# A change to a kernel

A Trainium2 kernel in raw Bass. Each change is traced through the code before it is run; then its result is given, and at the end why.

## The inputs

From the reference program:

~~~python
D_MODEL = 1024
BATCH = 1
SEQ = 1024
DEPTH = 1
EXPAND = 2
D_INNER = EXPAND * D_MODEL
D_CONV = D_INNER // 2
D_RET = D_INNER - D_CONV
RET_HEADS = 4
RET_QK_DIM = 256
RET_V_DIM = D_RET // RET_HEADS
CONV_WIDTH = 31
CHUNK = 128
ROPE_BASE = 10000.0
NORM_EPS = 1e-6
N_IN = 3 * D_CONV + 2 * RET_HEADS * RET_QK_DIM + 2 * D_RET
_first_inputs = first_inputs
_narrow_inputs = first_inputs
CHUNK_2 = 64
D_MIX = D_MODEL
HEAD_DIM = 64
GROUP_W = D_MIX // 4
A_GROUPS = GROUP_W // HEAD_DIM
A_BLOCK = 128
B_HEADS = GROUP_W // HEAD_DIM
B_PREV_CHUNKS = 8
B_BAND = (B_PREV_CHUNKS + 1) * CHUNK_2
REL_CLIP = 128
C_HEADS = GROUP_W // HEAD_DIM
IDX_HEADS = 8
IDX_DIM = 64
TOPK_MAX = 256
Q_BLOCK = 128
T5_BUCKETS = 32
T5_MAX_DIST = 128
N_MEM = 256
M_HEADS = GROUP_W // HEAD_DIM
DEEPNORM_ALPHA = (2 * DEPTH) ** 0.25
DEEPNORM_BETA = (8 * DEPTH) ** -0.25
LN_EPS = 1e-5
D_IN = sum(SPLITS)
_first_inputs_2 = second_inputs
_narrow_inputs_2 = second_inputs
CHUNK_3 = 64
D_FF = 2816
def setup_inputs(seed=0):
    out = dict(first_inputs(seed))
    for name, value in second_inputs(seed + 1).items():
        if name != "x":
            out[name + "_2"] = value
    for name, value in third_inputs(seed + 2).items():
        if name != "x":
            out[name + "_3"] = value
    return out
def setup_inputs(seed=0):
    import zlib
    import numpy as np
    out = dict(_drawn_inputs(seed))
    spreads = {}
    factors = {}
    for name, (base, spread) in spreads.items():
        noise = np.random.default_rng([zlib.crc32(name.encode()), seed]).standard_normal(out[name].shape)
        drawn = base * np.exp(spread * noise) if base else spread * noise
        out[name] = __import__('jax').numpy.asarray(drawn.astype(out[name].dtype))
    for name, factor in factors.items():
        out[name] = (out[name] * factor).astype(out[name].dtype)
    return out
~~~

## The kernel

This version passes the check below. Parts that the changes do not touch are left out, as marked.

~~~python
from contextlib import ExitStack
import numpy as np
import concourse.bass as bass
from concourse import mybir
F32 = mybir.dt.float32
F32R = mybir.dt.float32r
I32 = mybir.dt.int32
ACT = mybir.ActivationFunctionType
ALU = mybir.AluOpType
AXX = mybir.AxisListType.X
P = 128
S = 1024
# ... lines 13 to 26 left out
FT = D_FF // P
LEVELS = 7
POOL_WINDOWS = (2, 4, 8, 16)
# ... lines 30 to 32 left out
COL = {}
# ... lines 34 to 44 left out
        self.eng, self.sem, self.n = eng, sem, 0
# ... lines 46 to 56 left out
def build(nc, a, out):
    top = ExitStack()
    held = []
    def sem(name):
        held.append(nc.alloc_semaphore(name))
        return held[-1]
# ... lines 63 to 66 left out
    def at(kb, name, shape, dt=F32):
        size = 4 * int(np.prod(shape[1:]))
        assert kb * 1024 + size <= 206 * 1024, (name, kb, size)
        return nc.alloc_sbuf_tensor_at(name, shape, dt, offset=17 * 1024 + int(kb * 1024))
    with top:
# ... lines 72 to 100 left out
        ada_mod = [at(kb, f"ada_mod{j}", [P, KT, HALF]) for j, kb in enumerate((52, 68, 85, 101))]
        ada_sum = [at(kb, f"ada_sum{j}", [P, HALF]) for j, kb in enumerate((181, 183, 201, 203))]
# ... lines 103 to 143 left out
        def open_scalar(act):
# ... lines 145 to 164 left out
            for half, tiles in enumerate(((0, 2), (4, 6, 7))):
# ... lines 166 to 305 left out
        def multiply_split(pe, parts, rhs, n, split, done, free, base, evac_base, pairs=(0, 1)):
            with pe.Fori(0, n // len(pairs)) as i:
                for j, pr in enumerate(pairs):
# ... lines 309 to 327 left out
        v_mm, trig_in, rot_step = sem("v_mm"), sem("trig_in"), sem("rot_step")
# ... lines 329 to 331 left out
        csum, sqsum, inv = conv_acc, rot2, rot1
        sq = [qk_st[:, 2, :], qk_st[:, 3, :], sig[:]]
        csum_ok, mu_mm, cent_ok, sq_ok, sqsum_ok, sq_mm, std_ok, inv_ok, scaled_ok, act_ok = (sem("ln_" + x) for x in (
            "csum", "mu", "cent", "sq", "sqsum", "sqmm", "std", "inv", "scaled", "act"))
# ... lines 336 to 424 left out
        def first_tensor(pe):
            for n in range(2, N_JOBS):
                pe.wait_ge(job_lo, n + 1)
                if is_row(n):
                    m = n - V0
                    for t in range(TT):
# ... lines 431 to 436 left out
                        if m % KT == KT - 1:
                            last.then_inc(v_mm, 1)
                    if m % KT == KT - 1:
                        pe.wait_ge(v_mm, (m // KT + 1) * TT)
# ... lines 441 to 466 left out
        def first_scalar(act):
# ... lines 468 to 473 left out
            for n in range(N_JOBS):
# ... lines 475 to 495 left out
                elif n < G0:
                    m = n - V0
                    if m % KT == KT - 1:
                        for t in range(TT):
                            act.wait_ge(v_mm, m // KT * TT + t + 1)
# ... lines 501 to 519 left out
                if n == G0 + 9:
                    act.wait_ge(sq_mm, 1)
                    nc.scalar.activation(inv[:], flat(pair[3]), ACT.Sqrt, bias=eps6[:]).then_inc(std_ok, 1)
# ... lines 523 to 527 left out
        def first_vector(dve):
# ... lines 529 to 563 left out
            def deviation():
                dve.wait_ge(std_ok, 1)
                nc.vector.reciprocal(inv[:], inv[:]).then_inc(inv_ok, 1)
            def scale():
                dve.wait_ge(inv_ok, 1)
                for k in range(KT):
                    nc.vector.tensor_tensor(cT[:, k, :], cT[:, k, :], inv[:], ALU.mult).then_inc(scaled_ok, 1)
# ... lines 571 to 642 left out
        rs = at(205.375, "rs", [P, 4, HEADS])
# ... lines 644 to 741 left out
            def transposes(c):
                pe.wait_ge(on_ok, HEADS * (c + 1))
                if c + 1 < TT - 1:
                    pe.wait_ge(kd_ok, HEADS * (c + 2))
                else:
                    pe.wait_ge(ot_ok, KT * c)
                for j in range(KT):
                    last = nc.tensor.transpose(pair[0][:, j // 4, j % 4 * P:(j % 4 + 1) * P],
                                               onorm[:, j // 2, j % 2 * P:(j % 2 + 1) * P], ident[:])
                last.then_inc(ot_mm, 1)
# ... lines 752 to 781 left out
        def ret_scalar(act):
# ... lines 783 to 801 left out
            for c in range(TT):
# ... lines 803 to 805 left out
                nc.scalar.activation(rs[:, 1, :], rs[:, 0, :], ACT.Sqrt, bias=eps6[:]).then_inc(rstd_ok, 1)
# ... lines 807 to 819 left out
        def ret_vector(dve):
# ... lines 821 to 834 left out
            for c in range(TT):
# ... lines 836 to 843 left out
                chain.then(nc.vector.tensor_tensor(rs[:, 3, :], mv[:, :, 1], dec[:, 0:HEADS], ALU.mult))
                nc.vector.tensor_tensor(rs[:, 0, :], rs[:, 3, :], dec[:, 0:HEADS], ALU.mult).then_inc(var_ok, 1)
# ... lines 846 to 852 left out
                chain.then(nc.vector.reciprocal(rs[:, 2, :], rs[:, 1, :]))
                chain.then(nc.vector.tensor_tensor(rs[:, 2, :], rs[:, 2, :], dec[:, 0:HEADS], ALU.mult))
                if c:
                    dve.wait_ge(ot_mm, c)
                for h in range(HEADS):
                    o = pair[2][:, h // 2, h % 2 * RET_DK:(h % 2 + 1) * RET_DK]
                    nc.vector.tensor_scalar(onorm[:, h, :], o, mv[:, h, 0:1], rs[:, 2, h:h + 1], ALU.subtract,
# ... lines 860 to 885 left out
        def project_out(tag, lhs, w_tile, w_order, w_loads, res_src, xt, tmp, small, g_bc, b_bc, g_src, b_src, dst,
# ... lines 887 to 911 left out
            def run_sync(sp):
                for i, (to, src, _) in enumerate(w_loads):
# ... lines 914 to 927 left out
            def run_tensor(pe, tail=()):
                def transposes(t):
                    pe.wait_ge(h_ok, t + 1)
                    if t > raw_from:
                        pe.wait_ge(raw_ok, t - raw_from)
                    elif t:
                        pe.wait_ge(lo_ok if parts else tr_ok, t)
                    for k in range(KT):
                        last = nc.tensor.transpose(pair[2][:, k // 4, k % 4 * P:(k % 4 + 1) * P],
                                                   xt[:, t % ring, k * P:(k + 1) * P], ident[:])
                    last.then_inc(tr_mm, 1)
# ... lines 939 to 946 left out
                for n, k in enumerate(w_order):
# ... lines 948 to 960 left out
                for t in range(2, TT):
                    pe.wait_ge(res_ok, t - 1)
                    for h in range(2):
                        for n, k in enumerate(w_order):
# ... lines 965 to 1063 left out
        def first_parts(pool, early, own, raw_w, w_parts, raw_x, x_parts, x_ready):
            chain = Count(pool, own)
            ones = ones_col[:].broadcast_to([P, D])
            for i, (raw, (high, low)) in enumerate(zip(raw_w + [raw_x], w_parts + [x_parts])):
# ... lines 1068 to 1076 left out
        xo = [at(kb, f"xo{i}", [P, D]) for i, kb in enumerate((169, 173, 177))]
# ... lines 1078 to 1091 left out
        o1_mm, gate_ok, res_ok, sq_done, rms_ok, rr_ok, rms_x, bn_ok, bnv_ok, sd_ok, cent_ok2, rv_ok, h_ok, tr_mm, tr_ok = (
            sem("o1_" + x) for x in ("mm", "gate", "res", "sq", "rms", "rr", "rmsx", "bn", "var", "sd", "cent", "rv",
                                     "h", "tr", "trok"))
# ... lines 1095 to 1097 left out
        N_STEPS, NEW = len(O_GROUPS) * NK, NK - 2
# ... lines 1099 to 1165 left out
        def out_tensor(pe):
            def transposes(t):
                pe.wait_ge(h_ok, t + 1)
                if t and t < TT - 1:
                    pe.wait_ge(h2_lo_ok, t)
                for k in range(KT):
                    last = nc.tensor.transpose(tr_bank(t, k // 4)[:, k % 4 * P:(k % 4 + 1) * P],
                                               xo[t % 3][:, k * P:(k + 1) * P], ident[:])
                last.then_inc(tr_mm, 1)
            for n in range(N_STEPS):
# ... lines 1176 to 1183 left out
                for j, t in enumerate(O_GROUPS[g]):
# ... lines 1185 to 1220 left out
        def out_scalar(act):
# ... lines 1222 to 1248 left out
            for g, tokens in enumerate(O_GROUPS):
                at0 = NEW * (g + 1)
                highs(at0 + 2)
# ... lines 1252 to 1254 left out
                for j, t in enumerate(tokens):
# ... lines 1256 to 1260 left out
                    if j == 1:
                        highs(at0 + 3)
                act.wait_ge(sq_done, tokens[-1] + 1)
                nc.scalar.activation(sd1, ssq, ACT.Sqrt, bias=eps6[:], scale=1.0 / D).then_inc(rms_ok, 1)
                highs(at0 + 6)
# ... lines 1266 to 1269 left out
                for j, t in enumerate(tokens):
                    highs(at0 + 12 + j)
# ... lines 1272 to 1275 left out
        def out_vector(dve):
# ... lines 1277 to 1317 left out
            for g, tokens in enumerate(O_GROUPS):
                at0 = NEW * (g + 1)
                if g:
                    for j, t in enumerate(O_GROUPS[g - 1]):
                        out_lows(dve, NEW * g + 12 + j)
                        low_part(t)
                out_lows(dve, at0 + 2)
                add(0, tokens[0])
                out_lows(dve, at0 + 2)
                for j, t in enumerate(tokens[1:]):
                    add(j + 1, t)
                out_lows(dve, at0 + 3)
# ... lines 1330 to 1334 left out
                for j, t in enumerate(tokens):
                    normalize(j, t)
                    out_lows(dve, at0 + 4 + j)
                for j, t in enumerate(tokens):
                    center(j, t)
                    if j == 1:
                        out_lows(dve, at0 + 7)
# ... lines 1342 to 1344 left out
                for j, t in enumerate(tokens):
                    finish(j, t)
                    out_lows(dve, at0 + 8 + j)
# ... lines 1348 to 1355 left out
        reached = [at(kb, f"reached{t}", [P, (t + 1) * P], mybir.dt.uint8) for t, kb in ((6, 19.0625), (7, 14.5))]
# ... lines 1357 to 1381 left out
        ch_part_lo = [at(kb, f"ch_lo{i}", [P, KT, P], F32R) for i, kb in enumerate((5, 9, 201))]
        ch_part_hi = [at(kb, f"ch_hi{i}", [P, KT, P], F32R) for i, kb in enumerate((177, 104, 108, 176.5, 180.5))]
# ... lines 1384 to 1388 left out
        corner_set, counts_ok, step_ok, cand_ok, thr_ok, tie_step, reach_ok, sums_ok = (sem("top_" + x) for x in (
            "corner", "counts", "step", "cand", "thr", "tie", "reach", "sums"))
# ... lines 1391 to 1403 left out
        FILL_STEPS, WIDE = 2 * KT + KT * TT, next(n for n, (t, g) in enumerate(logits) if t == 4)
# ... lines 1405 to 1581 left out
        def mix_scalar(act):
# ... lines 1583 to 1595 left out
            def sums(first, end):
                for b in range(first, end):
                    for i, t in enumerate((7, 6)):
# ... lines 1599 to 1613 left out
            for n, (t, g) in enumerate(logits):
# ... lines 1615 to 1652 left out
        def mix_vector(dve):
# ... lines 1654 to 1692 left out
            def count(n, t, least, op):
                w, at0 = (t + 1) * P, (counts_upto(n) if n else 0) + t - 2
                if at0 >= 2:
                    dve.wait_ge(counts_ok, at0 - 1)
# ... lines 1697 to 1699 left out
            for n, o in enumerate(QB):
# ... lines 1701 to 1713 left out
            for n, (t, g) in enumerate(logits):
# ... lines 1715 to 1721 left out
                    dve.wait_ge(acc_ok, n)
                    nc.vector.scalar_tensor_tensor(sc, relu[:, n % 2, 0:w], iws[:, t, g:g + 1], sc, ALU.mult,
                                                   ALU.add).then_inc(acc_ok, 1)
                if n == ROW_LOW_AT:
                    row_low(1, 0)
                for t in range(TT):
                    if n == ROW_PIECE_AT[t]:
                        row_evacuation(1, t)
            dve.wait_ge(acc_ok, len(logits))
            for t in range(2, TT):
                last = nc.vector.memset(choice[0:64, SC_AT[t] + t * P + 64:SC_AT[t] + (t + 1) * P], 0.98 * LOWEST)
            last.then_inc(corner_set, 1)
            dve.wait_ge(corner_set, 1)
            found, room = top_f[:, 0, :], top_f[:, 1, :]
            thr, cand, step = top_i[:, 0, :], top_i[:, 1, :], top_i[:, 2, :]
            for t in range(2, TT):
                count(0, t, 0.0, ALU.is_ge)
            dve.wait_ge(counts_ok, 6)
            nc.vector.tensor_scalar(thr, found, TOPK - 0.5, 1.0, ALU.is_ge, ALU.subtract).then_inc(thr_ok, 1)
            dve.wait_ge(thr_ok, 1)
            nc.vector.tensor_scalar(cand, thr, 1 << 30, None, ALU.bitwise_xor).then_inc(cand_ok, 1)
            for n in range(31):
                bit = 30 - n
                dve.wait_ge(cand_ok, n + 1)
                for t in (7, 6):
                    nc.vector.tensor_scalar(reached[t - 6][:], scores(t), cand[:, t - 2:t - 1].bitcast(F32), None,
                                            ALU.is_ge).then_inc(reach_ok, 1)
                for t in range(2, 6):
                    count(n + 1, t, cand[:, t - 2:t - 1].bitcast(F32), ALU.is_ge)
                dve.wait_ge(counts_ok, counts_upto(n + 2))
                dve.wait_ge(sums_ok, 2 * (n + 1))
                nc.vector.tensor_scalar(step, found, TOPK - 0.5, float(1 << bit), ALU.is_ge, ALU.mult).then_inc(step_ok, 1)
                dve.wait_ge(step_ok, n + 1)
                dve.wait_ge(thr_ok, n + 1)
                if bit:
                    nc.vector.scalar_tensor_tensor(cand, thr, 1 << (bit - 1), step, ALU.bitwise_xor,
                                                   ALU.bitwise_xor).then_inc(cand_ok, 1)
                nc.vector.tensor_tensor(thr, thr, step, ALU.bitwise_xor).then_inc(thr_ok, 1)
                if n == 8:
                    gate_statistics()
                if n == 22:
                    gate_norm()
                if n in (27, 28):
                    gate_product(n - 27)
            dve.wait_ge(thr_ok, 32)
            for t in range(2, TT):
                count(32, t, thr[:, t - 2:t - 1].bitcast(F32), ALU.is_gt)
            dve.wait_ge(counts_ok, counts_upto(32) + 6)
            nc.vector.tensor_scalar(room, found, -1.0, float(TOPK), ALU.mult, ALU.add).then_inc(tie_step, 1)
            for n in range(TIES_AHEAD):
                tie_operation(dve, n)
        def tie_operation(dve, n):
            t, i = 2 + n // 6, n % 6
            sc, x = choice[:, SC_AT[t]:SC_AT[t] + (t + 1) * P], tie[:, 0:(t + 1) * P]
            least, room = top_i[:, 0, t - 2:t - 1].bitcast(F32), top_f[:, 1, t - 2:t - 1]
            dve.wait_ge(tie_step, n + 1)
            if i == 0:
                nc.vector.tensor_scalar(x, sc, least, None, ALU.is_equal).then_inc(tie_step, 1)
            elif i == 1:
                nc.vector.tensor_tensor_scan(out=x, data0=ones_col[:].broadcast_to([P, (t + 1) * P]), data1=x, initial=0.0,
                                             op0=ALU.mult, op1=ALU.add).then_inc(tie_step, 1)
            elif i == 2:
                nc.vector.tensor_scalar(x, x, room, None, ALU.is_le).then_inc(tie_step, 1)
            elif i == 3:
                nc.vector.scalar_tensor_tensor(x, sc, least, x, ALU.is_ge, ALU.mult).then_inc(tie_step, 1)
            elif i == 4:
                nc.vector.scalar_tensor_tensor(sc, sc, least, x, ALU.is_gt, ALU.max).then_inc(tie_step, 1)
            else:
                nc.vector.tensor_scalar(sc, sc, 1.0, -NEG, ALU.subtract, ALU.mult).then_inc(tie_step, 1)
        bias_b = [at(201, "bias_b0", [P, 2, BAND]), at(46, "bias_b1", [P, 2, BAND])]
        T5_NEAR = 4 * P
        t5 = at(84, "t5", [P, HEADS, T5_NEAR])
        t5_far = at(92, "t5_far", [P, HEADS])
        w_o2 = at(116, "w_o2", [P, KT, D])
        w_o2_ahead = [at(kb, f"w_o2_{k}", [P, D]) for k, kb in ((6, 180), (7, 201))]
        w_o2_hi = [at(kb, f"w_o2_hi{k}", [P, D], F32R) for k, kb in enumerate((36, 40, 24, 28, 32, 16, 20, 44))]
        w_o2_lo = at(116, "w_o2_lo", [P, KT, D], F32R)
        x2_first = [at(13 + i, f"x2_first{i}", [P, 2 * P], F32R)[:] for i in range(2)]
        def w_o2_tile(k):
            return w_o2_ahead[k - 6][:] if k >= 6 else w_o2[:, k, :]
# ... lines 1802 to 1808 stand in the diff
        def row_values(name):
            at0 = R2[name][0]
            return lambda kt, h: row2[:, kt, at0 + h * 64:at0 + (h + 1) * 64]
        s_x, pt_x = at(36, "s_x", [P, 4, BAND]), at(5, "pt_x", [P, 4, BAND])
        s_c, pt_c = at(100, "s_c", [P, 4, S]), at(20, "pt_c", [P, 4, S])
        group_m = {"q": chan("mq"), "gate": chan("mg"), "out": 6, "span": lambda t: (0, 2), "bias": None, "mask": None,
                   "keys": lambda h: kmT[64 * (h % 2):64 * (h % 2) + 64, h // 2, :],
                   "v": lambda kt, h: vm[:, kt, h * 64:(h + 1) * 64], "s": s_x, "pt": pt_x}
        group_b = {"q": chan("bq"), "gate": chan("bg"), "out": 2, "span": lambda t: (max(0, t - 4), min(t + 1, 5)),
                   "bias": lambda h, t, w: bias_b[h // 2][:, h % 2, BAND - w:BAND], "mask": lambda t: None,
                   "keys": chan_keys("bk"), "v": row_values("bv"), "s": s_x, "pt": pt_x}
        group_c = {"q": chan("cq"), "gate": chan("cg"), "out": 4, "span": lambda t: (0, t + 1),
                   "bias": lambda h, t, w: t5[:, h, T5_NEAR - min(w, 2 * P if t >= 4 else w):T5_NEAR],
                   "mask": lambda t: choice[:, SC_AT[t]:SC_AT[t] + (t + 1) * P] if t >= 2 else None,
                   "keys": chan_keys("ck"), "v": row_values("cv"), "s": s_c, "pt": pt_c}
        at_items = [(g, t, p) for g in (group_m, group_b, group_c) for t in range(TT) for p in range(2)]
        N_ITEMS, FIRST_B, FIRST_C = len(at_items), 2 * TT, 4 * TT
        def width(n):
            return at_items[n][0]["span"](at_items[n][1])[1] * P
        units = []
        last_unit = []
        for n in range(N_ITEMS):
            tiles = width(n) // P
            for hh in range(2):
                units += [(n, hh, k0, min(4, tiles - k0)) for k0 in range(0, tiles, 4)]
            last_unit.append(len(units))
        units_of = [[u for u in range(len(units)) if units[u][0] == n] for n in range(N_ITEMS)]
        t_bank = [pair[2][:, 0, :], pair[2][:, 1, :]]
        biased = [0]
        for n in range(N_ITEMS):
            biased.append(biased[-1] + (2 if at_items[n][0]["bias"] else 0))
# ... lines 1840 to 1847 stand in the diff
            return pair[3][:, m % 2, 0:P]
        def rep_slot(m):
            return pair[3][:, m % 2, P:2 * P]
        def score_banks(n):
            if width(n) > HALF:
                return (0, 1)
            return (n % 2,)
        def free_when(n):
            users = [m for m in range(n) if set(score_banks(m)) & set(score_banks(n))]
            return users[-1] if users else None
        def score_view(n, hh):
            b = score_banks(n)
            return flat(pair[hh])[:, b[0] * HALF:b[0] * HALF + width(n)]
        def attend_sync(sp):
            sp.wait_ge(ch_mm, N_CH)
            sp.dma_start(bias_b[1][:], a["bias_b"][:, 2:4, :]).then_inc(at_bias[1], 16)
            sp.dma_start(bias_b[0][:], a["bias_b"][:, 0:2, :]).then_inc(at_bias[0], 16)
            sp.wait_ge(a_mixed, 2)
            sp.dma_start(t5[:], a["bias_c"]).then_inc(at_c, 16)
            sp.dma_start(t5_far[:], bcast(a["bias_far"], 0, HEADS)).then_inc(at_c, 16)
            sp.wait_ge(mixed_ok, FIRST_C)
            for k in (0, 1, 6, 7):
                sp.dma_start(w_o2_tile(k), a["w_out2"][:, k, :]).then_inc(wo2_early, 16)
        def attend_tensor(pe):
            def scores(n):
                g, t, p = at_items[n]
                first, _ = g["span"](t)
                before = free_when(n)
                if before is not None:
                    if at_items[before][0]["bias"]:
                        pe.wait_ge(drained, biased[before + 1])
                    else:
                        pe.wait_ge(ex_ok, 2 * before + 2)
                for c0 in range(0, width(n), HALF):
                    w = min(HALF, width(n) - c0)
                    for hh in range(2):
                        r = 64 * hh
                        last = nc.tensor.matmul(pair[hh][:, score_banks(n)[c0 // HALF], 0:w],
                                                chT[g["q"] + p][r:r + 64, t * P:(t + 1) * P],
                                                g["keys"](2 * p + hh)[:, first * P + c0:first * P + c0 + w],
                                                start=True, stop=True)
                        if c0 + w == width(n):
                            last.then_inc(atsc_mm, 1)
            def transposes(n, hh):
                for u in units_of[n]:
                    _, h_, k0, count = units[u]
                    if h_ != hh:
                        continue
                    pe.wait_ge(ex_ok, 2 * n + hh + 1)
                    if u >= 2:
                        pe.wait_ge(pt_ok, u - 1)
                    for k in range(count):
                        last = nc.tensor.transpose(t_bank[u % 2][:, k * P:(k + 1) * P],
                                                   at_items[n][0]["s"][:, n % 2 * 2 + hh, (k0 + k) * P:(k0 + k + 1) * P],
                                                   ident[:])
                    last.then_inc(attr_mm, 1)
            def values(n):
                g, t, p = at_items[n]
                first, tiles = g["span"](t)
                pe.wait_ge(pt_ok, last_unit[n])
                if n >= 2:
                    pe.wait_ge(mixed_ok, n - 1)
                for k in range(tiles):
                    for hh in range(2):
# ... lines 1912 to 1931 stand in the diff
                g, t, p = at_items[n]
                s_ = g["s"][:, n % 2 * 2 + hh, 0:width(n)]
                act.wait_ge(sc_max, 2 * n + hh + 1)
                if g["bias"] is None and n >= 2:
                    act.wait_ge(attr_mm, last_unit[n - 2])
                nc.scalar.activation(s_, s_ if g["bias"] else score_view(n, hh), ACT.Exp,
                                     bias=nmax[:, n % 2 * 2 + hh:n % 2 * 2 + hh + 1],
                                     accum_out=sums[:, n % 4 * 2 + hh:n % 4 * 2 + hh + 1]).then_inc(ex_ok, 1)
            def copies(n, hh):
                for u in units_of[n]:
                    _, h_, k0, count = units[u]
                    if h_ != hh:
# ... lines 1944 to 1950 stand in the diff
                for hh in range(2):
                    if n >= 1:
                        copies(n - 1, hh)
                    if n < N_ITEMS:
                        exponent(n, hh)
        def attend_vector(dve):
            def maxima(n, hh):
                g, t, p = at_items[n]
                w, i = width(n), n % 2 * 2 + hh
                s_, p_, m_ = g["s"][:, i, 0:w], score_view(n, hh), mx[:, i:i + 1]
                dve.wait_ge(atsc_mm, 2 * n + hh + 1)
                if n >= 2:
                    dve.wait_ge(ex_ok, 2 * (n - 2) + hh + 1)
                if g["bias"] is None:
                    nc.vector.tensor_reduce(nmax[:, i:i + 1], p_, op=ALU.max, axis=AXX, negate=True).then_inc(sc_max, 1)
                else:
                    if n >= 2:
                        dve.wait_ge(attr_mm, last_unit[n - 2])
                    bias, mask = g["bias"](2 * p + hh, t, w), g["mask"](t)
                    if mask is None:
                        nc.vector.tensor_tensor_reduce(out=s_, in0=p_, in1=bias, scale=1.0, scalar=LOWEST,
                                                       op0=ALU.add, op1=ALU.max, accum_out=m_).then_inc(maxed, 1)
                        dve.wait_ge(maxed, biased[n] + hh + 1)
                        dve.sem_inc(drained, 1)
                    elif t >= 4:
                        far, near, f_ = slice(0, w - 2 * P), slice(w - 2 * P, w), mx_far[:, i:i + 1]
                        nc.vector.tensor_tensor(s_[:, near], p_[:, near], bias, ALU.add).then_inc(far_max, 1)
                        dve.wait_ge(tie_step, 1 + 6 * (t - 1))
                        nc.vector.tensor_tensor_reduce(out=s_[:, far], in0=p_[:, far], in1=mask[:, far], scale=1.0,
                                                       scalar=LOWEST, op0=ALU.add, op1=ALU.max,
                                                       accum_out=f_).then_inc(far_max, 1)
                        far_count[0] += 2
                        dve.wait_ge(far_max, far_count[0] - 1)
                        nc.vector.tensor_tensor_reduce(out=s_[:, near], in0=s_[:, near], in1=mask[:, near], scale=1.0,
                                                       scalar=LOWEST, op0=ALU.add, op1=ALU.max,
                                                       accum_out=m_).then_inc(maxed, 1)
                        dve.wait_ge(far_max, far_count[0])
                        dve.sem_inc(drained, 1)
                        dve.wait_ge(maxed, biased[n] + hh + 1)
                        nc.vector.tensor_scalar(nmax[:, i:i + 1], m_, f_, -1.0, ALU.max, ALU.mult).then_inc(sc_max, 1)
                        return
                    else:
                        nc.vector.tensor_tensor(s_, p_, bias, ALU.add).then_inc(drained, 1)
                        dve.wait_ge(drained, biased[n] + hh + 1)
                        dve.wait_ge(tie_step, 1 + 6 * (t - 1))
                        nc.vector.tensor_tensor_reduce(out=s_, in0=s_, in1=mask, scale=1.0, scalar=LOWEST,
                                                       op0=ALU.add, op1=ALU.max, accum_out=m_).then_inc(maxed, 1)
                    dve.wait_ge(maxed, biased[n] + hh + 1)
# ... lines 1999 to 2010 stand in the diff
                tok = slice(t * P, (t + 1) * P)
                dve.wait_ge(pv_mm, n + 1)
                nc.vector.tensor_tensor(gated_rep[:, n % 2, :], rep_slot(n), chT[g["gate"] + p][:, tok],
                                        ALU.mult).then_inc(rep_ok, 1)
                dve.wait_ge(rep_ok, n + 1)
                nc.vector.tensor_tensor(mixedT[:, g["out"] + p, tok], o_slot(n), gated_rep[:, n % 2, :],
                                        ALU.mult).then_inc(mixed_ok, 1)
            for n in range(N_ITEMS + 3):
                if n == FIRST_B:
                    for i, b in enumerate(bias_b):
                        dve.wait_ge(at_bias[i], 16)
                        nc.vector.memset(b[0:64, :, BAND - 64:BAND], NEG)
                        nc.vector.memset(b[64:128, :, 0:64], NEG).then_inc(corner_ok, 1)
                    dve.wait_ge(corner_ok, 2)
                if n == FIRST_C:
                    dve.wait_ge(at_c, 32)
                    nc.vector.tensor_tensor(t5[:], t5[:], t5_far[:].rearrange("p (h o) -> p h o", o=1).broadcast_to(
                        [P, HEADS, T5_NEAR]), ALU.subtract).then_inc(corner_ok, 1)
                    dve.wait_ge(corner_ok, 3)
                    nc.vector.memset(t5[0:64, :, T5_NEAR - 64:T5_NEAR], NEG).then_inc(corner_ok, 1)
                    dve.wait_ge(corner_ok, 4)
                if n < N_ITEMS:
                    maxima(n, 0)
                if 0 <= n - 1 < N_ITEMS:
                    reciprocals(n - 1)
                if n < N_ITEMS:
                    maxima(n, 1)
                if n >= 3:
                    mix(n - 3)
                if TIES_AHEAD + n < N_TIES:
                    tie_operation(dve, TIES_AHEAD + n)
        with nc.Block() as block:
            @block.sync
            def _(sp):
                first_sync(sp)
                ret_sync(sp)
                out_sync(sp)
                mix_sync(sp)
                attend_sync(sp)
            @block.tensor
            def _(pe):
                first_tensor(pe)
                ret_tensor(pe)
                out_tensor(pe)
                mix_tensor(pe)
                attend_tensor(pe)
            @block.scalar
            def _(act):
                first_scalar(act)
                ret_scalar(act)
                out_scalar(act)
                mix_scalar(act)
                attend_scalar(act)
            @block.vector
            def _(dve):
                first_vector(dve)
                ret_vector(dve)
                out_vector(dve)
                mix_vector(dve)
                attend_vector(dve)
            @block.gpsimd
            def _(pool):
                ret_gpsimd(pool)
                mix_gpsimd(pool)
        clear_semaphores()
        h3T = (at(84, "h3_hi", [P, KT, S], F32R), at(174, "h3_lo", [P, KT, S], F32R))
        p3_w = [sem(f"p3_w{s}") for s in range(3)]
        P3_ORDER = [0, 1, 2, 3, 4, 8, 5, 9, 6, 10, 7, 11, 12, 13, 14, 15]
        N_WIN = sum(4 + w.bit_length() - 1 for w in POOL_WINDOWS)
        def w3_tile(n):
            return a["w_ch3"][P3_ORDER[n], :, :]
        def first_of_third(sp):
            for n in range(2):
                sp.dma_start(wt[:, n, :, :], w3_tile(n).rearrange("p (k c) -> p k c", k=KT)).then_inc(p3_w[n], 16)
        h3 = nc.dram_tensor("h3", (S, D), F32, kind="Internal").ap()
        ALPHA = float(2.0 ** 0.25)
        mixed_lo = at(52, "mixed_lo", [P, KT, S], F32R)
        second_out = project_out("out2", lambda k, t: mixedT[:, k, t * P:(t + 1) * P], w_o2_tile,
                    [0, 1, 6, 7, 2, 3, 4, 5],
                    [(w_o2[:, k:k + 2, :], a["w_out2"][:, k:k + 2, :], n) for n, k in ((4, 2), (6, 4))], h2,
# ... lines 2091 to 2104 left out
        p3_lo = [at(kb, f"p3_lo{i}", [P, KT, P], F32R)[:] for i, kb in enumerate((5, 9, 116))]
        p3_hi_at = [at(kb, f"p3_hi{i}", [P, KT, P], F32R)[:] for i, kb in enumerate((120, 124, 48, 148))]
# ... lines 2107 to 2168 left out
        with nc.Block() as block:
# ... lines 2170 to 2285 left out
                def transposes(c):
                    pe.wait_ge(on3_ok, c + 1)
                    if c:
                        pe.wait_ge(y3_ok, c)
                    for h in range(HEADS):
                        last = nc.tensor.transpose(pair[2][:, 0, h * P:(h + 1) * P], on3[:, h, :], ident[:])
                    last.then_inc(ot3_mm, 1)
# ... lines 2293 to 2325 left out
            def _(act):
# ... lines 2327 to 2357 left out
                for w in range(N_T3):
# ... lines 2359 to 2361 left out
                    for i, n in enumerate(todo):
# ... lines 2363 to 2377 left out
                for i, t in enumerate(I_ORDER):
# ... lines 2379 to 2396 left out
            def _(dve):
# ... lines 2398 to 2413 left out
                for g, w in enumerate(POOL_WINDOWS):
# ... lines 2415 to 2507 left out
                for i, t in enumerate(I_ORDER):
# ... lines 2509 to 2556 left out
        up_parts = [[at(kb, f"up_{name}{n}", [P, KT, P], F32R)[:] for name, kb in zip(("hi", "lo"), places)]
                    for n, places in enumerate(((156, 80), (201, 9), (184, 172), (176, 180)))]
# ... lines 2559 to 2566 left out
        t_parts = {name: [at(kb, f"{name}_{part}", [P, 4, HALF], F32R)[:] for part, kb in zip(("hi", "lo"), places)]
                   for name, places in (("t3", (88, 96)), ("t2", (104, 112)), ("t1", (80, 136)), ("t4", (128, 120)))}
        tile3_raw = at(144, "tile3_raw", [P, KT, P])
        t_sums = {name: at(kb, f"{name}_raw", [P, 4, HALF])[:]
                  for name, kb in (("t3", 96), ("t2", 112), ("t1", 136), ("t4", 120))}
# ... lines 2572 to 2600 left out
        def tile_cols(tile, tap):
            at0 = COL["conv_w_3"][0] + tap * 2 * FT + tile
            return cols[:, at0:at0 + 1]
        def bias_col(tile):
            at0 = COL["conv_b_3"][0] + tile
            return cols[:, at0:at0 + 1]
# ... lines 2607 to 2610 left out
        def two(kb, name, dt=F32):
            return at(kb, name, [P, 2, HALF], dt)[:]
        def apart(kb, name, dt=F32):
            return at(kb, name, [P, 2, D], dt)[:, :, 0:HALF]
        def one(kb, name, dt=F32):
            return at(kb, name, [P, 1, HALF], dt)[:]
# ... lines 2617 to 2619 left out
        wb = [two(kb, f"wb{c}") for c, kb in enumerate((80, 84, 164, 168))] + [apart(50, "wb4"), one(14, "wb5")]
        xc = [apart(kb, f"xc{c}") for c, kb in enumerate((34, 42, 66, 74, 18))] + [one(26, "xc5")]
# ... lines 2622 to 2624 left out
        slots = [[two(88 + 16 * s + 4 * i, f"dn_{part}{s}", F32R) for i, part in enumerate(("x_hi", "x_lo", "w_hi", "w_lo"))]
                 for s in range(2)]
        last_slots = [[apart(kb, f"dn_last2_{i}", F32R) for i, kb in enumerate((34, 42, 66, 74))],
                      [two(120 + 4 * i, f"dn_last3_{i}", F32R) for i in range(4)],
                      [two(142 + 4 * i, f"dn_last4_{i}", F32R) for i in range(4)],
                      [one(kb, f"dn_last5_{i}", F32R) for i, kb in enumerate((136, 138, 158, 160))]]
# ... lines 2631 to 3371 left out
def shape_constants():
# ... lines 3373 to 3387 left out
    inv = np.stack([1.0 / np.minimum(np.arange(1, 17), w) for w in POOL_WINDOWS]).astype(f)
    return {
        "ident": np.eye(P, dtype=f), "cosT": np.cos(theta).astype(f), "sinT": np.sin(theta).astype(f),
        "ret_mask": mask.astype(f), "qk_dec": np.concatenate([qdec, kdec], 1).astype(f),
        "levels": lev, "pool_inv": np.ascontiguousarray(np.broadcast_to(inv[None], (P, 4, 16))),
# ... lines 3393 to 3455 left out
~~~

## The check

Each version is built for the chip and then run in the instruction-level simulator with its race detector on. The run must end, and the outputs must be finite and agree with the reference within bounds. A version can fail by a data race, a semaphore race, a deadlock, NaN or inf, wrong values, a read of memory that it has not written, or a refusal by the build. The simulator fills memory that was never written with NaN and refuses most reads of bytes that still belong to an earlier tile.

## Change 1, to the kernel above

~~~diff
--- before.py
+++ after.py
@@ -1802,7 +1802,7 @@
         small_x = at(177, "small_x", [P, 32])
         nmax, sums, mx, rsum = small_x[:, 0:4], small_x[:, 4:12], small_x[:, 12:16], small_x[:, 16:24]
         mx_far = small_x[:, 24:28]
-        sums_rep = at(178, "sums_rep", [P, 2, 2, 64])
+        sums_rep = at(181, "sums_rep", [P, 4, 2, 64])
         gated_rep = at(179, "gated_rep", [P, 2, P])
         def chan_keys(name):
             return lambda h: chT[chan(name, h // 2)][64 * (h % 2):64 * (h % 2) + 64, :]
@@ -1840,8 +1840,8 @@
         at_bias = [sem(f"at_bias{i}") for i in range(2)]
         at_c, atsc_mm, drained, maxed, sc_max, ex_ok = (sem("at_" + x) for x in (
             "t5", "sc", "drained", "maxed", "max", "exp"))
-        attr_mm, pt_ok, pv_mm, inv_sums, rs_ok, rep_ok, mixed_ok, corner_ok, far_max = (sem("at_" + x) for x in (
-            "tr", "pt", "pv", "inv", "rs", "rep", "mixed", "corner", "far_max"))
+        attr_mm, pt_ok, v_mm, pv_mm, inv_sums, rs_ok, rep_ok, mixed_ok, corner_ok, far_max = (sem("at_" + x) for x in (
+            "tr", "pt", "v", "pv", "inv", "rs", "rep", "mixed", "corner", "far_max"))
         far_count = [0]
         wo2_early, wo2_own = sem("wo2_early"), sem("wo2_own")
         def o_slot(m):
@@ -1912,20 +1912,27 @@
                         last = nc.tensor.matmul(o_slot(n)[64 * hh:64 * hh + 64, :], g["v"](first + k, 2 * p + hh),
                                                 g["pt"][:, n % 2 * 2 + hh, k * P:(k + 1) * P],
                                                 start=(k == 0), stop=(k == tiles - 1))
+                last.then_inc(v_mm, 1)
+            def repeated(n):
                 pe.wait_ge(rs_ok, n + 1)
-                nc.tensor.transpose(rep_slot(n), sums_rep[:, n % 2, :, :].rearrange("p h d -> p (h d)"),
+                nc.tensor.transpose(rep_slot(n), sums_rep[:, n % 4, :, :].rearrange("p h d -> p (h d)"),
                                     ident[:]).then_inc(pv_mm, 1)
             pe.wait_ge(ch_out, N_CH - 2)
-            for n in range(N_ITEMS + 2):
+            for n in range(N_ITEMS + 3):
+                narrow = 0 <= n - 1 < N_ITEMS and len(units_of[n - 1]) == 2
                 if n < N_ITEMS:
                     scores(n)
                 if n == 0:
                     pe.wait_ge(ch_out, N_CH)
                 if 0 <= n - 1 < N_ITEMS:
                     transposes(n - 1, 0)
-                if n >= 2:
+                if narrow:
+                    transposes(n - 1, 1)
+                if n >= 3:
+                    repeated(n - 3)
+                if 0 <= n - 2 < N_ITEMS:
                     values(n - 2)
-                if 0 <= n - 1 < N_ITEMS:
+                if 0 <= n - 1 < N_ITEMS and not narrow:
                     transposes(n - 1, 1)
         def attend_scalar(act):
             def exponent(n, hh):
@@ -1944,7 +1951,7 @@
                         continue
                     act.wait_ge(attr_mm, u + 1)
                     if n >= 2:
-                        act.wait_ge(pv_mm, n - 1)
+                        act.wait_ge(v_mm, n - 1)
                     nc.scalar.activation(at_items[n][0]["pt"][:, n % 2 * 2 + hh, k0 * P:(k0 + count) * P],
                                          t_bank[u % 2][:, 0:count * P], ACT.Copy).then_inc(pt_ok, 1)
             for n in range(N_ITEMS + 1):
@@ -1999,12 +2006,12 @@
                     nc.vector.tensor_scalar(nmax[:, i:i + 1], m_, -1.0, None, ALU.mult).then_inc(sc_max, 1)
             def reciprocals(n):
                 dve.wait_ge(ex_ok, 2 * n + 2)
-                if n >= 2:
-                    dve.wait_ge(pv_mm, n - 1)
+                if n >= 4:
+                    dve.wait_ge(pv_mm, n - 3)
                 at0 = n % 4 * 2
                 nc.vector.reciprocal(rsum[:, at0:at0 + 2], sums[:, at0:at0 + 2]).then_inc(inv_sums, 1)
                 dve.wait_ge(inv_sums, n + 1)
-                nc.vector.tensor_copy(sums_rep[:, n % 2, :, :], rsum[:, at0:at0 + 2].rearrange(
+                nc.vector.tensor_copy(sums_rep[:, n % 4, :, :], rsum[:, at0:at0 + 2].rearrange(
                     "p (h o) -> p h o", o=1).broadcast_to([P, 2, 64])).then_inc(rs_ok, 1)
             def mix(n):
                 g, t, p = at_items[n]
~~~

### Trace

1. The hunks, in order.
   - `sums_rep` moves from 178 to 181 and grows from `[P, 2, 2, 64]` to `[P, 4, 2, 64]`.
   - A new semaphore `at_v` is bound to the name `v_mm`.
   - `values(n)` ends with an increment of `v_mm`. The `rs_ok` wait and the transpose into `rep_slot` become `repeated(n)`, which reads `sums_rep` slot n % 4 and increments `pv_mm`.
   - The PE loop gains a trip. `repeated(n - 3)` runs before `values(n - 2)`, and narrow items do both transpose halves before `values`.
   - `copies` waits on `v_mm` instead of `pv_mm`.
   - `reciprocals` waits `pv_mm >= n - 3` from n = 4 and writes slot n % 4.

2. New PE order, deadlock question.
   - Trip 3 (narrow): scores(3), transposes(2,0), transposes(2,1), repeated(0), values(1). transposes(2,1) needs `ex_ok >= 6`. ACT reaches that in its trip 2 after copies(1,1), which needs transposes(1,1) from PE trip 2. The maxima for item 2 come in DVE trip 2, where reciprocals(1) needs only `ex_ok >= 4`.
   - Trip n: values(n-2) needs `mixed_ok >= n - 3`, that is mix(n-4), done in DVE trip n-1. That mix needs `pv_mm >= n - 3`, that is repeated(n-4), in PE trip n-1.
   - DVE trip n: mix(n-3) needs repeated(n-3), which PE issues in trip n behind transposes(n-1,1). Those need the exponents of item n-1, whose maxima DVE did in trip n-1.
   - Last trips, with N_ITEMS = 48: PE trip 49 does repeated(46) and values(47), and trip 50 does repeated(47). DVE trip 50 does mix(47). No cycle appears.

3. PSUM question: can `repeated` or `values` overwrite something still being read?
   - `o_slot(m)` and `rep_slot(m)` share bank m % 2 of `pair[3]`.
   - values(n-2) overwrites the bank of item n-4 and waits for mix(n-4).
   - repeated(n-3) writes the bank where values(n-3) has finished. The previous reader, mix(n-5), was covered by the `mixed_ok >= n - 4` wait of values(n-3).
   - The transpose clears bits only after that item's accumulation is complete, since matmuls complete in program order. This place is ordered.

4. Name question: does `v_mm` collide?
   - `v_mm, trig_in, rot_step = sem("v_mm"), ...` already binds this name in `build`. `first_tensor` and `first_scalar` read it as a closure and are called only inside the block, after the rebinding. All their increments and waits therefore go to `at_v`.
   - Both ends of the first stage move together, so that stage still counts right. However, `at_v` carries those increments into attention: with TT = 8, that is 8 for every completed V group. Unless an unseen line clears it, `act.wait_ge(v_mm, n - 1)` is met too early.
   - Does that open the `pt` slots? copies(n) also waits `attr_mm >= u + 1`, raised by transposes of item n in PE trip n+1. values(n-2), the earlier reader of slot n % 2, was issued in PE trip n. The Trainium skill's TensorE page says matmuls start and complete in program order, so `attr_mm` already implies that reader is done. The weak wait leaves no hole in `pt`. All increments come from PE in order.

5. `sums_rep` slot reuse.
   - reciprocals(4) writes slot 0 after `pv_mm >= 1`, that is repeated(0), its reader.
   - reciprocals(47) writes slot 3 after `pv_mm >= 44`, that is repeated(43). `rsum` also has four item slots, and its copy for item n-4 precedes that same event.
   - The ring itself is correct.

6. The place of `sums_rep`, in bytes per partition from the `at` base.
   - Size is 4 * 2 * 64 * 4 = 2048, so it spans 181 to 183 KiB.
   - `ch_part_hi` has a tile at 180.5 of KT * P * 4 = 4096 bytes, 180.5 to 184.5. Its PE readers belong to `mix_tensor`, issued before scores(0). The first DVE write of `sums_rep` follows `ex_ok >= 2`, hence scores(0), hence those matmuls. That neighbour is closed.
   - `w_o2_ahead = [at(kb, f"w_o2_{k}", [P, D]) for k, kb in ((6, 180), (7, 201))]`: tile 6 starts at 180. With D = 1024 it is 4096 bytes, 180 to 184 KiB. It contains the whole of the new `sums_rep`. The old placement, 178 to 179 with `gated_rep` at 179 to 180, ended just below it.

7. Is tile 6 loaded only after attention?
   - `attend_sync` does `sp.wait_ge(mixed_ok, FIRST_C)` and then loads k in (0, 1, 6, 7). FIRST_C = 4 * TT = 32, while N_ITEMS = 48.
   - `mixed_ok` reaches 32 with mix(31), in DVE trip 34. By then reciprocals(33) has run in the same trip, and repeated(32) and repeated(33), reading slots 0 and 1, are PE trips 35 and 36.
   - DVE trip 35 writes slot 2 through reciprocals(34), and this goes on to item 47 in slot 3.
   - The DMA into 180 to 184 KiB is in flight on SP after `mixed_ok = 32`. No wait links it to the later `sums_rep` writes or PE reads, and `wo2_early` is not waited for by `reciprocals` or `repeated`.
   - The DMA write is therefore unordered against both the DVE writes for items 34 to 47 and the PE reads of items 33 to 47. In data terms, either the sums become weights or the weight tile loses 2 KiB in every partition.

8. Operand legality. The transpose input is `[P, 128]` fp32 from SBUF, as before, with only the slot index changed. The DVE copy is SBUF to SBUF. The address 181 + 2 KiB is far below 206 KiB. Nothing here gives a build refusal.

9. Weighing. The PE reordering, the rings and the PSUM banks hold, and the rebound `v_mm` is masked by PE order. The overlap of `sums_rep` with `w_o2_6` is present on every schedule, since the load is released 16 items before the end. Wrong values would follow too, but the race detector meets the unordered accesses first. The forecast is a data race in SBUF between the SP load of weight tile 6 and the DVE/PE use of `sums_rep` in group C.

Verdict before the run: it fails with a data race (chance of passing: 3 in 100).

### Result

The version failed with a data race.

~~~text
RaceCondition: Single-core race (core 0)
WRITE(w_o2_6_691) without proper synchronization with prior op READ(sums_rep_705) which is PE instruction #6585, but this WRITE is only synchronized with PE instructions through #6576. The current op is SDMA packets on HWDGE queue of SP (qSPDynamicHW) engines 0,1,2,3,4,5,6,7,8,9,10,11,12,13,14,15 (#219 on engine 0).
Prior Instruction I-8303 :  PE Matmult wait:S[at_rs]>=33 out=[dt.float32@pair3_set+128:[[1024, 128], [1, 128]]] in=[dt.float32@ident_50_set:[[128, 128], [1, 128]], dt.float32@sums_rep_705_set:[[512, 128], [1, 128]]] start_tensor_calc=True stop_tensor_calc=True is_transpose=True tile_size=(128, 128) tile_position=(0, 0)  update:S[at_pv]++1
Current Instruction I-1122 :  SP DMACopy out=[dt.float32@w_o2_6_691_set:[[1024, 128], [1, 1024]]] in=[dt.float32@in_w_out2_set+6144:[[8192, 128], [1, 1024]]] queue=qSPDynamicHW mode=Copy oob_is_err=True cce_op=AluOpType.bypass single_packet=False ant_dge_precooked=True  update:S[wo2_early]+=16
~~~

## Trying a fix

Steps 6 and 7 found this. The WRITE of `w_o2_6_691` is the SP load at 180 KiB; the READ of `sums_rep_705`, PE #6585 waiting `at_rs` >= 33, is `repeated(32)`. Synchronization reaches #6576 only. Three slots fit below tile 6, at 177.5 to 179.

~~~diff
--- before.py
+++ after.py
@@ -1803,5 +1803,5 @@
         nmax, sums, mx, rsum = small_x[:, 0:4], small_x[:, 4:12], small_x[:, 12:16], small_x[:, 16:24]
         mx_far = small_x[:, 24:28]
-        sums_rep = at(181, "sums_rep", [P, 4, 2, 64])
+        sums_rep = at(177.5, "sums_rep", [P, 3, 2, 64])
         gated_rep = at(179, "gated_rep", [P, 2, P])
         def chan_keys(name):
@@ -1916,5 +1916,5 @@
             def repeated(n):
                 pe.wait_ge(rs_ok, n + 1)
-                nc.tensor.transpose(rep_slot(n), sums_rep[:, n % 4, :, :].rearrange("p h d -> p (h d)"),
+                nc.tensor.transpose(rep_slot(n), sums_rep[:, n % 3, :, :].rearrange("p h d -> p (h d)"),
                                     ident[:]).then_inc(pv_mm, 1)
             pe.wait_ge(ch_out, N_CH - 2)
@@ -2007,10 +2007,10 @@
             def reciprocals(n):
                 dve.wait_ge(ex_ok, 2 * n + 2)
-                if n >= 4:
-                    dve.wait_ge(pv_mm, n - 3)
+                if n >= 3:
+                    dve.wait_ge(pv_mm, n - 2)
                 at0 = n % 4 * 2
                 nc.vector.reciprocal(rsum[:, at0:at0 + 2], sums[:, at0:at0 + 2]).then_inc(inv_sums, 1)
                 dve.wait_ge(inv_sums, n + 1)
-                nc.vector.tensor_copy(sums_rep[:, n % 4, :, :], rsum[:, at0:at0 + 2].rearrange(
+                nc.vector.tensor_copy(sums_rep[:, n % 3, :, :], rsum[:, at0:at0 + 2].rearrange(
                     "p (h o) -> p h o", o=1).broadcast_to([P, 2, 64])).then_inc(rs_ok, 1)
             def mix(n):
~~~

Three slots take 1536 bytes, between `small_x`, ending at 177.125, and `gated_rep` at 179, so tile 6 is untouched. `reciprocals(n)` waits for `repeated(n - 3)`, which `mix(n - 3)` already awaited one DVE trip earlier, so no cycle is added. Left are an unseen tile at 177.5 to 178, unlikely since `ch_part_hi` covered it, and faults after item 32 that the race hid. Chance of passing: 88 in 100.

The patched version passed the check.

The run confirms that three slots at 177.5 to 179 pass in the simulator; the patched version was not run on a chip. The patch cures the overlap and adds no effective order. It gives up the fourth slot. That 177.5 to 178 was free was a guess at left-out lines. Another place to mend is the load of tile 6: released at `mixed_ok` 48, it would follow the last use, giving up overlap with attention.

## Why change 1 failed

A load over bytes that compute engines other than its issuer still use needs a wait or a barrier that covers their last use; the rule comes from the code and the message. Before the change the same load was safe because `sums_rep` stood at 178 to 179.

A chip would be harmed: the code makes both users share bytes. The Trainium skill's architecture overview says engines synchronise only through semaphores, so weights or reciprocals can be lost.

The trace in hindsight. The forecast was right, and steps 6 and 7 decided it.

Step 7 is false in "the PE reads of items 33 to 47": they are items 32 to 47, and `repeated(32)` is the reported read. The same step had already listed `repeated(32)` as later.

Step 2 is too broad in "behind transposes(n-1,1)": that order holds only for narrow items. For an item with more than two units the loop runs `transposes(n - 1, 1)` after `repeated(n - 3)` and `values(n - 2)`, so there `repeated(n - 3)` stands behind `transposes(n - 1, 0)` alone. The exponents it then depends on are a subset of those the step named, so its conclusion stands.

Step 6 rested on left-out lines for the readers of `ch_part_hi`. In step 4 the number of early increments and any clearing of the rebound `v_mm` are also left out. The patched version keeps that name and the new PE order, so the simulator accepts both, which settles steps 2 and 4 for the check only. The ring of four in step 5 is now one of three, with the wait in `reciprocals` moved to match.

To carry over. When a buffer at a hand-set address is moved or grown, list every tile whose bytes overlap it, including tiles prefetched for the next stage. Compare the semaphore value that releases such a load with the buffer's last read and write.
